# A change to a kernel

A Trainium2 kernel in raw Bass. Each change is traced through the code before it is run; then its result is given, and at the end why.

## The inputs

From the reference program:

~~~python
D_MODEL = 1024
BATCH = 1
SEQ = 512
DEPTH = 1
SSM_WIDTH = 512
SSM_GROUP = 16
SSM_GROUPS = SSM_WIDTH // SSM_GROUP
SSM_STATE = 64
DT_MIN = 0.001
DT_MAX = 0.1
N_HEADS = 8
N_KV_HEADS = 2
HEAD_DIM = 64
Q_PER_KV = N_HEADS // N_KV_HEADS
ATTN_WIDTH = N_HEADS * HEAD_DIM
KV_WIDTH = N_KV_HEADS * HEAD_DIM
WINDOW = 128
BLOCK = 128
SPLITS = (SSM_WIDTH,
          SSM_WIDTH + ATTN_WIDTH,
          SSM_WIDTH + ATTN_WIDTH + KV_WIDTH,
          SSM_WIDTH + ATTN_WIDTH + 2 * KV_WIDTH,
          SSM_WIDTH + ATTN_WIDTH + 2 * KV_WIDTH + D_MODEL)
IN_COLS = SSM_WIDTH + ATTN_WIDTH + 2 * KV_WIDTH + 2 * D_MODEL
N_GROUPS = 4
EXPERTS_PER_GROUP = 4
N_EXPERTS = N_GROUPS * EXPERTS_PER_GROUP
TOP_K = 2
D_EXPERT = 256
EPS = 1e-6
NEG = -1e30
kernel_name = "hybrid_s5_swa_sink_hmoe"
~~~

The reference program's inputs, by name, type and shape:

~~~text
x: float32 [1, 512, 1024]
norm_mix: float32 [1, 1024]
w_in: float32 [1, 1024, 3328]
ssm_lam_re: float32 [1, 32, 64]
ssm_lam_im: float32 [1, 32, 64]
ssm_log_dt: float32 [1, 32]
ssm_b_re: float32 [1, 32, 64, 16]
ssm_b_im: float32 [1, 32, 64, 16]
ssm_c_re: float32 [1, 32, 16, 64]
ssm_c_im: float32 [1, 32, 16, 64]
ssm_d: float32 [1, 512]
w_ssm_glu_val: float32 [1, 512, 1024]
w_ssm_glu_gate: float32 [1, 512, 1024]
q_norm: float32 [1, 64]
k_norm: float32 [1, 64]
attn_sinks: float32 [1, 8]
w_attn_up: float32 [1, 512, 1024]
w_out: float32 [1, 1024, 1024]
norm_ffn: float32 [1, 1024]
w_coarse: float32 [1, 1024, 4]
w_fine: float32 [1, 1024, 16]
w_expert_up: float32 [1, 16, 1024, 512]
w_expert_down: float32 [1, 16, 256, 1024]
~~~

## The kernel

This version passes the check below. Parts that the changes do not touch are left out, as marked.

~~~python
import math
from contextlib import ExitStack
import concourse.bass as bass
from concourse import mybir
F32 = mybir.dt.float32
F32R = mybir.dt.float32r
I32 = mybir.dt.int32
U32 = mybir.dt.uint32
ALU = mybir.AluOpType
ACT = mybir.ActivationFunctionType
AX_X = mybir.AxisListType.X
P = 128
# ... lines 13 to 16 left out
HIDE = 1e30
GELU_IN = math.sqrt(2.0 / math.pi)
GELU_CUBE = 0.044715
def hybrid_layer(nc, x, norm_mix, w_in, lam_re, lam_im, log_dt, b_re, b_im, c_re, c_im, d_skip,
                 w_glu_val, w_glu_gate, q_norm, k_norm, sinks, w_attn_up, w_out, norm_ffn,
                 w_coarse, w_fine, w_up, w_down, out):
    SEQ, D = x.shape[1], x.shape[2]
# ... lines 24 to 27 left out
    GROUPS, STATE = lam_re.shape[1], lam_re.shape[2]
# ... lines 29 to 33 left out
    TCH = 2 * GCH
    HEADS, HD = sinks.shape[1], q_norm.shape[1]
    KVH = 2
    QPK = HEADS // KVH
# ... lines 38 to 47 left out
    NQ = TT * KVH
# ... lines 49 to 52 left out
    with ExitStack() as ctx:
        def sb(name, shape, dt=F32):
            return ctx.enter_context(nc.sbuf_tensor(name, shape, dt))
        def sem(name):
            return ctx.enter_context(nc.semaphore(name))
        SLOT = DC * 512
# ... lines 59 to 61 left out
        sizes = dict(raw=2 * PIECE, pair=4 * PIECE, ht=2 * SLOT, uz=CT_ * 512, qy=4 * 512, gs=SLOT, ga=SLOT, u4=ST * CH,
                     att=3 * 1024, v=TT * KW, kt=KVH * SEQ, rot=4 * SPC * CH // 2, ssm=max(SSM_FLOATS, 4 * DOWN + 6 * 256))
# ... lines 64 to 66 left out
        arenas = [sb("arena_front", [P, n_front]), sb("arena_back", [P, sum(sizes.values()) - n_front])]
# ... lines 68 to 71 left out
        def part(name, start, size, /, **dims):
            o = at[name] + start
            v = arenas[0][:, o:o + size] if name in front else arenas[1][:, o - n_front:o - n_front + size]
            if dims:
                v = v.rearrange("row (%s) -> row %s" % (" ".join(dims), " ".join(dims)),
                                **{k: d for k, d in list(dims.items())[1:]})
            return v
        def rounded(name, where, start, shape):
            return nc.alloc_sbuf_tensor_at(name, shape, F32R, offset=arena_at + 4 * (at[where] + start))
        raw = [part("raw", s * PIECE, PIECE) for s in range(2)]
        places = [("pair", 0), ("pair", 2 * PIECE), ("ht", 0), ("ht", 2 * PIECE)]
        split = rounded("split", "pair", 0, [P, 2, 2, 2, PIECE])
        q_split = rounded("q_split", "gs", 0, [P, 2, 2, PIECE])
# ... lines 85 to 87 left out
        h_high = rounded("h_high", "ht", 0, [P, DC, SEQ])
        h_low = rounded("h_low", "ht", SLOT, [P, DC, SEQ])
        m_high = rounded("m_high", "gs", 0, [P, DC, SEQ])
        m_low = rounded("m_low", "ga", 0, [P, DC, SEQ])
        down = [part("ssm", s * DOWN, DOWN, k=2, n=D) for s in range(2)]
        up_high = [rounded(f"up_high{s}", "gs", s * SLOT, [P, SLOT]) for s in range(2)]
        down_high = [rounded(f"down_high{s}", "ssm", (2 + s) * DOWN, [P, DOWN]) for s in range(2)]
        down_low = [rounded(f"down_low{s}", "ssm", s * DOWN, [P, DOWN]) for s in range(2)]
        x_in = part("gs", 0, SLOT, t=TT, d=D)
        xn = part("ga", 0, SLOT, t=TT, d=D)
        mix_gain = part("qy", 0, D)
        ffn_gain = part("kt", 0, D)
        x2 = part("uz", 0, SLOT, t=TT, d=D)
        ts_gate = part("gs", 0, SLOT, m=DC, t=SEQ)
        ta_gate = part("ga", 0, SLOT, m=DC, t=SEQ)
        uT = part("uz", 0, CT_ * 512, c=CT_, j=SUB, n=CH)
        zT = part("uz", 0, CT_ * 512, c=CT_, t=SEQ)
        qT = part("qy", 0, 4 * 512, h=4, t=SEQ)
        u4 = part("u4", 0, ST * CH, s=ST, n=CH)
        qk_raw = [part("att", 512 * i, 512, h=HEADS, d=HD) for i in range(2)]
        qk_sq = [part("att", 1024 + 512 * i, 512, h=HEADS, d=HD) for i in range(2)]
        qk_nrm = [part("att", 2048 + 512 * i, 512, h=HEADS, d=HD) for i in range(2)]
        v_tok = part("v", 0, TT * KW, t=TT, n=KW)
        kT = part("kt", 0, KVH * SEQ, g=KVH, t=SEQ)
        probs = [part("att", 1024 * i, 1024, h=QPK, k=2 * P) for i in range(2)]
        pT = part("att", 2048, 1024, f=2, h=QPK, q=P)
        def R(i):
            return part("att", i * P, P)[0:ST, :]
# ... lines 116 to 121 left out
        def spart(name, start=0, size=None, /, **dims):
            return part("ssm", ssm[name][0] + start, size or ssm[name][1], **dims)
# ... lines 124 to 133 left out
        xg = [part("raw", D * i, D) for i in range(2)]
        xgT = [part("raw", 2 * D + D * i, D, k=DC, n=P) for i in range(2)]
        xt_high = [rounded("xt_high0", "raw", 2 * D, [P, DC, P]), rounded("xt_high1", "u4", 0, [P, DC, P])]
        xt_low = [rounded("xt_low0", "raw", 3 * D, [P, DC, P]), rounded("xt_low1", "u4", D, [P, DC, P])]
        h2 = [part("u4", D * i, D) for i in range(2)]
        y_out = [part("att", 1280 + D * i, D) for i in range(2)]
        at_high = [rounded(f"at_high{i}", "att", 1280 + 2 * D + 512 * i, [P, 2, P]) for i in range(2)]
        at_low = [rounded(f"at_low{i}", "att", 1280 + 2 * D + 512 * i + 256, [P, 2, P]) for i in range(2)]
        actT = part("att", 1280 + 2 * D, 256, k=2, n=P)
        th_e = [part("ssm", 4 * DOWN + 256 * i, 256) for i in range(2)]
        a1_e = [part("ssm", 4 * DOWN + 512 + 256 * i, 256) for i in range(2)]
        act_e = [part("ssm", 4 * DOWN + 1024 + 256 * i, 256) for i in range(2)]
        pick = [rounded(f"pick{i}", "rot", 512 * i, [P, TT, CAP])[:] for i in range(2)]
        gath = [part("pair", D * i, D) for i in range(2 * TT)]
        ident = sb("ident", [P, P])
# ... lines 149 to 155 stand in the diff
        par_i = sb("par_i", [P, 1], I32)
        par = sb("par", [P, 3])
        half_col = sb("half_col", [P, 16])
        halfpi = sb("halfpi", [P, 1])
        d_col = sb("d_col", [P, CT_])
        qg = sb("qg", [P, 3])
        sink = sb("sink", [P, HEADS])
        ssq = sb("ssq", [P, 2 * TT])
        rstd = sb("rstd", [P, 2 * TT])
        qss = sb("qss", [P, 2 * TT, HEADS])
        qrs = sb("qrs", [P, 2 * TT, HEADS])
        ldt = sb("ldt", [ST, 2, 2])
        prm = sb("prm", [P, 7, ST])
        b_raw = spart("Sre", 0, 512, f=2, s=ST, h=GCH)
        c_raw = spart("Sim", 0, 512, f=2, c=CT_, p=STATE)
        c_exp = part("ga", 0, 1024, f=2, c=CT_, g=2, p=STATE)
        pw = sb("pw", [P, 2, SUB + 1, ST])
        pw_down = sb("pw_down", [P, 2, SUB - 1, ST])
        e1 = sb("e1", [P, 2, 3, ST])
        sc_t = sb("sc_t", [P, 6, ST])
        et = part("rot", 0, 4 * SPC * CH // 2, f=4, s=SPC, n=CH // 2)
        weight_tmp = sb("weight_tmp", [P, SPC, SUB * TCH])
        smx = sb("smx", [P, 2, 6, QPK])
        rw = sb("rw", [P, DC, NG + NE])
        rt = part("att", 0, 12 * TT * NE, f=12, t=TT, e=NE)
        lg = part("att", 768, TT * (NG + NE), t=TT, n=NG + NE)
        rs_ = sb("rs_", [P, 16, TT])
        tg = rounded("tg", "att", 1024, [P, NE, TT, 4])
        pos = sb("pos", [P, NE, TT])
        cnt = sb("cnt", [P, NE])
        flag_f = sb("flag_f", [P, 1])
        flag = sb("flag", [1, 1], I32)
        idx_all = sb("idx_all", [P, NE], U32)
        gate_all = sb("gate_all", [P, NE])
        idx = sb("idx", [P, 2], U32)
        gate = sb("gate", [P, 1])
        dest = sb("dest", [P, 2, TT], U32)
# ... lines 193 to 196 left out
        sc = [bank("sc0"), bank("sc1")]
        mb = [bank("m0"), bank("m1")]
        const_ready = sem("const_ready")
# ... lines 200 to 209 left out
        down_loaded = [sem(f"down_loaded{s}") for s in range(2)]
        sq_done = sem("sq_done")
        var_done = sem("var_done")
        rstd_done = sem("rstd_done")
        xn_done = sem("xn_done")
        pj_full, tp_full = sem("pj_full"), sem("tp_full")
        pj_free = [sem("pj_free0"), sem("pj_free1")]
        tp_free = [sem("tp_free0"), sem("tp_free1")]
        uT_done, u4_loaded = sem("uT_done"), sem("u4_loaded")
# ... lines 219 to 225 stand in the diff
        rows_done, cexp_done, bbd_done = (sem(n) for n in ("rows_done", "cexp_done", "bbd_done"))
        rot_done = sem("rot_done")
        e_done = sem("e_done")
        w1_done, w1T_done, cl_done, toep_done = (sem(n) for n in ("w1_done", "w1T_done", "cl_done", "toep_done"))
        bu_full, bu_read, S_done = sem("bu_full"), sem("bu_read"), sem("S_done")
        y_full, y_evac, z_full, yv_done = (sem(n) for n in ("y_full", "y_evac", "z_full", "yv_done"))
        z_sq, z_arg, z_th, z_done = (sem(n) for n in ("z_sq", "z_arg", "z_th", "z_done"))
        mg_full, mg_act, mg_free, merged_done = (sem(n) for n in ("mg_full", "mg_act", "mg_free", "merged_done"))
        x2_done = sem("x2_done")
# ... lines 235 to 253 left out
        pj_order, tp_order = [], []
        for t in range(TT):
            tp_order += [("h", t, f) for f in range(2)]
        pj_order += [("u", c) for c in range(CT_)]
        tp_order += [("prm",), ("ct", 0), ("ct", 1)]
        for j in range(2 * TT):
            pj_order += [("qkv", j)]
            if j >= 2:
                tp_order += [("qkt", j - 2)]
        tp_order += [("qkt", j) for j in range(2 * TT - 2, 2 * TT)]
        for i in range(2 * DC + 1):
            if i < 2 * DC:
                pj_order += [("gate", i)]
            if i % 4 == 0 and i < 2 * DC:
                tp_order += [("w", i // 4, 0), ("w", i // 4, 1)]
            if i % 4 == 2:
                tp_order += [("k", i // 4)]
            if i % 2 == 1:
                tp_order += [("pt", i // 2, f) for f in range(2 if i // 2 >= KVH else 1)]
            if i % 2 == 0 and i >= 2:
                pj_order += [("av", i // 2 - 1)]
        n_pj, n_tp = len(pj_order), len(tp_order)
        def uses(order, key):
            n = order.index(key)
            return n, n % 2, n // 2
# ... lines 279 to 284 left out
        P_U, P_QKV, P_G, P_M, P_OUT = 0, 2, 5, 5 + DC, 5 + 2 * DC
# ... lines 286 to 293 left out
        ring = [part(name, o, SLOT) for name, o in (places[split_place(P_OUT + e)] for e in range(4))]
        up_low = [rounded(f"up_low{e}", *places[split_place(P_OUT + e)], [P, SLOT]) for e in range(4)]
# ... lines 296 to 315 left out
        def split_high(n):
# ... lines 317 to 319 left out
            elif P_QKV < n < P_G:
                nc.scalar.wait_ge(tp_full, tp_order.index(("ct", 1)) + 1)
# ... lines 322 to 324 left out
            nc.scalar.activation(w_high[split_place(n)][:, 0:z], raw[n % 2][:, 0:z], ACT.Copy).then_inc(high_done, 1)
# ... lines 326 to 350 left out
        def _(sp):
# ... lines 352 to 378 left out
            sp.dma_start(sink[:], sinks[0:1, :].broadcast_to([P, HEADS])).then_inc(small_loaded, 16)
# ... lines 380 to 435 left out
        def _(g):
            n_pool = [0]
            def link(ins):
                n_pool[0] += 1
                ins.then_inc(pool_chain, 1)
                g.wait_ge(pool_chain, n_pool[0])
            g.memset(half_col[:], -0.5).then_inc(const_ready, 1)
            g.memset(halfpi[:], math.pi / 2).then_inc(const_ready, 1)
            link(g.memset(ident[:], 0.0))
            g.affine_select(out=ident[:], in_=ident[:], compare_op=ALU.not_equal, fill=1.0, base=0,
                            pattern=[[-1, P]], channel_multiplier=1).then_inc(const_ready, 1)
            g.iota(par_i[:], pattern=[[0, 1]], base=0, channel_multiplier=1).then_inc(const_ready, 1)
            g.wait_ge(const_ready, 1)
            def inverse_root(dst, src, width, ready, n, done):
                g.wait_ge(ready, n)
                g.tensor_tensor(dst, src, half_col[:, 0:width], ALU.pow).then_inc(done, 1)
            for t in range(TT):
                inverse_root(rstd[:, t:t + 1], ssq[:, t:t + 1], 1, var_done, t + 1, rstd_done)
            split_low(g, 0)
            link(g.memset(ones[:], 1.0))
            g.affine_select(out=before[:], in_=ones[:], compare_op=ALU.is_gt, fill=0.0, base=0,
                            pattern=[[1, P]], channel_multiplier=-1).then_inc(const_ready, 1)
            g.iota(slot_no[:], pattern=[[1, CAP]], base=0, channel_multiplier=0,
                   allow_small_or_imprecise_dtypes=True).then_inc(const_ready, 1)
            g.iota(tok_id[:], pattern=[[P, TT]], base=0, channel_multiplier=1,
                   allow_small_or_imprecise_dtypes=True).then_inc(const_ready, 1)
            g.iota(e_no[:], pattern=[[1, NE]], base=0, channel_multiplier=0,
# ... lines 463 to 474 stand in the diff
                    g.wait_ge(S_done, c)
                g.memset(Ec[:, :, 0:1], 1.0)
                link(g.memset(Es[:, :, 0:1], 0.0))
                g.tensor_copy(Ec[:, :, 1:2], e1[:, 0, 2, s0].rearrange("p (s o) -> p s o", o=1))
                link(g.tensor_copy(Es[:, :, 1:2], e1[:, 1, 2, s0].rearrange("p (s o) -> p s o", o=1)))
                m = 1
                while m < CH // 2:
                    er, ei = Ec[:, :, m:m + 1], Es[:, :, m:m + 1]
                    tq = et[:, :, :, 0:1]
# ... lines 484 to 499 left out
                g.sem_inc(e_done, 1)
            g.wait_ge(rot_done, 1)
            rotations(0)
            for j in range(2 * TT):
                H = KVH if j < TT else HEADS
# ... lines 505 to 512 left out
            def gather(e2, e, n_free):
# ... lines 514 to 517 left out
                g.sem_inc(gather_turn, 1)
# ... lines 519 to 553 left out
            with g.If(over > 0):
                with g.Fori(0, MORE * NE) as b:
                    g.wait_ge(o_idx, b + 1)
                    g.sem_inc(gather_turn, 1)
# ... lines 558 to 574 left out
        def _(act):
# ... lines 576 to 580 left out
            act.activation(ldt[:, 1, :], ldt[:, 0, :], ACT.Exp).then_inc(prm_act, 1)
            act.wait_ge(prm_dve, 1)
            act.activation(R(5), R(2), ACT.Exp).then_inc(prm_act, 1)
            act.activation(R(6), R(2), ACT.Exp, scale=float(SUB)).then_inc(prm_act, 1)
# ... lines 585 to 588 left out
            act.wait_ge(const_ready, 2)
            act.activation(R(7), R(4), ACT.Sin).then_inc(prm_act, 1)
            act.activation(R(8), R(9), ACT.Sin, scale=-1.0, bias=halfpi[0:ST, :]).then_inc(prm_act, 1)
            for n in range(2 * TT):
                t, f = n // 2, n % 2
                m, b, _ = uses(tp_order, ("h", t, f))
                act.wait_ge(tp_full, m + 1)
                act.activation(h_high[:, 4 * f:4 * f + 4, t * P:(t + 1) * P], tp[b][:].rearrange("p (k n) -> p k n", k=4),
                               ACT.Copy).then_inc(h_high_done, 1)
                if n == 1:
                    split_high(0)
            split_high(1)
            for c in range(CT_):
                n, b, _ = uses(pj_order, ("u", c))
                act.wait_ge(pj_full, n + 1)
                act.activation(uT[:, c].rearrange("p j n -> p n j"), pj[b][:].rearrange("p (n j) -> p n j", j=SUB),
                               ACT.Copy).then_inc(pj_free[b], 1)
                act.wait_ge(pj_free[b], uses(pj_order, ("u", c))[2] + 1)
                act.sem_inc(uT_done, 1)
                if c == 2:
                    split_high(2)
            split_high(P_QKV + 1)
            for j in range(2 * TT):
                n, b, _ = uses(pj_order, ("qkv", j))
                W = KW if j < TT else AW
                act.wait_ge(pj_full, n + 1)
                if j >= 2:
                    act.wait_ge(qk_norm, j - 1)
                act.activation(qk_sq[j % 2][:, 0:W // HD, :], pj[b][:, 0:W], ACT.Square).then_inc(qk_evac, 1)
                if j < TT:
                    act.activation(v_tok[:, j, :], pj[b][:, KW:2 * KW], ACT.Copy).then_inc(v_done, 1)
# ... lines 620 to 625 stand in the diff
                act.activation(dst, src, ACT.Copy).then_inc(zy_high, 1)
            for i in range(2 * DC + 1):
                if i < 2 * DC:
                    n, b, used = uses(pj_order, ("gate", i))
                    act.wait_ge(pj_full, n + 1)
                    dst = ts_gate[:, i, :] if i < DC else ta_gate[:, i - DC, :]
                    act.activation(dst, pj[b][:], ACT.Tanh, scale=0.5).then_inc(pj_free[b], 1)
                    if i % 2 == 0:
                        split_high(P_G + 1 + i // 2)
                    act.wait_ge(pj_free[b], used + 1)
                    act.sem_inc(gates_done, 1)
                    if i == 2 * DC - 1:
                        high_zy(0, z_done, CT_ - 1)
                if i % 4 == 0 and i < 2 * DC:
# ... lines 640 to 642 left out
                    for f in range(2):
                        n, b, _ = uses(tp_order, ("w", c, f))
                        act.wait_ge(tp_full, n + 1)
                        act.activation(w1T[:, f], tp[b][:], ACT.Copy).then_inc(tp_free[b], 1)
                        act.wait_ge(tp_free[b], uses(tp_order, ("w", c, f))[2] + 1)
                        act.sem_inc(w1T_done, 1)
                if i % 4 == 2:
                    c = i // 4
                    n, b, _ = uses(tp_order, ("k", c))
                    act.wait_ge(tp_full, n + 1)
# ... lines 653 to 656 left out
                    for j in range(SUB):
                        ins = act.activation(toep[j * TCH:(j + 1) * TCH, :, j * TCH:], kps[:, :, 0:(SUB - j) * TCH], ACT.Copy)
                        ins.then_inc(toep_done if j < SUB - 1 else tp_free[b], 1)
                    act.wait_ge(tp_free[b], uses(tp_order, ("k", c))[2] + 1)
                    act.sem_inc(toep_done, 1)
                if i % 2 == 0 and i >= 2:
                    a = i // 2 - 1
                    n, b, _ = uses(pj_order, ("av", a))
                    act.wait_ge(pj_full, n + 1)
                    blk, kv = a // KVH, a % KVH
                    act.activation(qT[:, 2 * kv:2 * kv + 2, blk * P:(blk + 1) * P],
                                   pj[b][:, 0:2 * P].rearrange("p (h q) -> p h q", h=2), ACT.Copy).then_inc(pj_free[b], 1)
                    act.wait_ge(pj_free[b], uses(pj_order, ("av", a))[2] + 1)
                    act.sem_inc(av_done, 1)
                    if a == NQ - 1:
                        high_zy(2, av_done, NQ)
                if i % 2 == 0 and i < 2 * DC:
# ... lines 674 to 681 stand in the diff
                if i % 2 == 0 and i < 2 * DC:
                    a = i // 2
                    W = 2 * P if a >= KVH else P
                    act.wait_ge(sum_ready, a + 1)
                    for h in range(QPK):
                        act.activation(probs[a % 2][:, h, 0:W], probs[a % 2][:, h, 0:W], ACT.Copy,
                                       scale=smx[:, a % 2, 5, h:h + 1]).then_inc(p_done, 1)
                if i % 4 == 0 and i >= 4:
                    c = i // 4 - 1
# ... lines 691 to 693 left out
                    act.activation(tb[2], tb[2], ACT.Tanh, scale=GELU_IN).then_inc(z_th, 1)
                if i % 2 == 1:
                    a = i // 2
                    if a:
                        act.wait_ge(pj_full, uses(pj_order, ("av", a - 1))[0] + 1)
                    for f in range(2 if a >= KVH else 1):
                        n, b, _ = uses(tp_order, ("pt", a, f))
                        act.wait_ge(tp_full, n + 1)
                        act.activation(pT[:, f], tp[b][:], ACT.Copy).then_inc(tp_free[b], 1)
                        act.wait_ge(tp_free[b], uses(tp_order, ("pt", a, f))[2] + 1)
                        act.sem_inc(pT_done, 1)
                if i % 4 == 3:
                    c = i // 4
                    act.wait_ge(y_full, c + 1)
                    act.activation(tb[0], mb[0][:], ACT.Copy).then_inc(y_evac, 1)
                    if c == CT_ - 1:
                        high_zy(1, av_done, NQ - KVH)
            high_zy(3, z_done, CT_)
            def merged_high(m):
                act.wait_ge(merged_done, m + 1)
                act.activation(m_high[:, m, :], merge_tmp(m)[:, 1, :], ACT.Copy).then_inc(m_high_done, 1)
            for m in range(DC):
# ... lines 716 to 719 left out
                act.activation(merge_tmp(m)[:, 0, :], merge_banks(m)[0][:], ACT.Tanh, scale=0.25).then_inc(mg_act, 1)
# ... lines 721 to 725 left out
            for t in range(TT):
                act.wait_ge(x2_done, NOUT * (t + 1))
                act.activation(part("att", t % 2 * D, D), x2[:, t, :], ACT.Square, accum_out=ssq[:, TT + t:TT + t + 1]).then_inc(sq_done, 1)
# ... lines 729 to 732 left out
                act.activation(h2[t % 2], xg[t % 2], ACT.Copy, scale=rstd[:, TT + t:TT + t + 1]).then_inc(h2_scaled, 1)
                act.wait_ge(h2_scaled, t + 1)
                act.dma_start(h2_rows[t * P:(t + 1) * P, :], h2[t % 2]).then_inc(h2_stored[t], 16)
            def high_up(e4, e, rnd, h):
# ... lines 737 to 740 left out
                act.activation(up_high[e4 % 2][:, half(h)], ring[e4][:, half(h)], ACT.Copy).then_inc(up_high_done, 1)
            def high_down(e4, e, rnd):
# ... lines 743 to 745 left out
                act.activation(down_high[e4 % 2][:], down[e4 % 2].rearrange("p k n -> p (k n)"), ACT.Copy).then_inc(down_high_done, 1)
            def high_rows(e4, e):
                for f in range(2):
                    act.wait_ge(xt_full, e * 2 + (f + 1))
                    act.activation(xt_high[e4 % 2][:, 4 * f:4 * f + 4, :], tp[f][:].rearrange("p (k n) -> p k n", k=4),
                                   ACT.Copy).then_inc(xt_high_done, 1)
            def high_act(e4, e):
                act.wait_ge(at_full, e + 1)
                act.activation(at_high[e4 % 2][:], sc[1][:, 0:2 * P].rearrange("p (k n) -> p k n", k=2), ACT.Copy).then_inc(at_high_done, 1)
            def rows_out(e4, e, n_store):
# ... lines 756 to 759 left out
                for h in range(2):
                    act.activation(y_out[b][:, h * 512:(h + 1) * 512], mb[h][:], ACT.Copy,
                                   scale=gate_all[:, bass.ds(e, 1)]).then_inc(y_scaled, 1)
                act.wait_ge(y_scaled, (e + 1) * 2)
                act.dma_start(y_rows[bass.ds(e * CAP, CAP), :], y_out[b]).then_inc(y_stored[b], 16)
            def step(r, e, rnd, before=True, two_before=True, last=False):
# ... lines 766 to 774 left out
                act.activation(th_e[r % 2], pj[r % 2][:, 0:DE], ACT.Tanh, scale=0.5).then_inc(th_done, 1)
# ... lines 776 to 783 left out
            act.activation(rt[:, 0, :, 0:NG], rt[:, 0, :, 0:NG], ACT.Exp).then_inc(r_act, 1)
            act.wait_ge(r_dve, 2)
            act.activation(rs_[:, 6, :], rs_[:, 6, :], ACT.Exp).then_inc(r_act, 1)
# ... lines 787 to 799 left out
            with act.If(over > 0):
                for b in range(2):
                    act.wait_ge(y_stored[b], 8 * NE)
                with act.Fori(0, MORE) as j:
                    with act.Fori(0, NE) as e:
                        act.wait_ge(o_up, j * NE + e + 1)
                        act.activation(th_e[0], pj[0][:, 0:DE], ACT.Tanh, scale=0.5).then_inc(o_th, 1)
                        act.wait_ge(o_at, j * NE + e + 1)
                        act.activation(actT, sc[1][:, 0:2 * P].rearrange("p (k n) -> p k n", k=2), ACT.Copy).then_inc(o_atd, 1)
                        act.wait_ge(o_dn, j * NE + e + 2)
                        for h in range(2):
                            act.activation(y_out[0][:, h * 512:(h + 1) * 512], mb[h][:], ACT.Copy,
                                           scale=gate[:, 0:1]).then_inc(o_y, 1)
# ... lines 813 to 816 left out
        def _(v):
            n_dve = [0]
            def mark(ins):
                n_dve[0] += 1
                ins.then_inc(dve_chain, 1)
            def settle():
                v.wait_ge(dve_chain, n_dve[0])
            def link(ins):
                mark(ins)
                settle()
            tt, ts, stt = v.tensor_tensor, v.tensor_scalar, v.scalar_tensor_tensor
            def scale_tile(t):
                v.wait_ge(rstd_done, t + 1)
                stt(xn[:, t, :], x_in[:, t, :], rstd[:, t:t + 1], mix_gain, ALU.mult, ALU.mult).then_inc(xn_done, 1)
            def norm2(t):
# ... lines 832 to 835 left out
                if t >= 2:
                    v.wait_ge(h2_scaled, t - 1)
                    v.wait_ge(tp_full, n_tp + 2 * (t - 1))
# ... lines 839 to 842 left out
            def norm2_turned(t):
                if t >= 2:
                    v.wait_ge(lg_full, t - 1)
                for f in range(2):
                    v.wait_ge(tp_full, n_tp + 2 * t + f + 1)
                    v.tensor_copy(xgT[t % 2][:, 4 * f:4 * f + 4, :], tp[f][:].rearrange("p (k n) -> p k n", k=4)
                                  ).then_inc(h2T_done, 1)
            def mean_var(dst, n):
                ts(dst, dst, 1.0 / n, EPS, ALU.mult, ALU.add).then_inc(var_done, 1)
# ... lines 852 to 900 left out
            v.sem_inc(rows_done, 1)
            split_low(v, 1)
            v.wait_ge(const_ready, 4)
# ... lines 904 to 911 left out
            v.sem_inc(cexp_done, 1)
            n, b, used = uses(tp_order, ("prm",))
            v.wait_ge(tp_full, n + 1)
# ... lines 915 to 922 left out
            def cmul(dst, a, b_, tmp):
# ... lines 924 to 928 left out
                mark(tt(dst[0], tmp(0), tmp(1), ALU.subtract))
                mark(tt(dst[1], tmp(2), tmp(3), ALU.add))
# ... lines 931 to 936 left out
            v.sem_inc(rot_done, 1)
# ... lines 938 to 954 left out
            v.sem_inc(bbd_done, 1)
            for gl in range(2):
                ps = slice(gl * STATE, (gl + 1) * STATE)
                cs = slice(gl * GCH, (gl + 1) * GCH)
                mark(tt(Bre[ps, :, cs], bt[0][ps], bt[1][ps], ALU.subtract))
                mark(tt(Bim[ps, :, cs], bt[2][ps], bt[3][ps], ALU.add))
            settle()
            split_low(v, 2)
            for f, dst in enumerate((Cre, Cim)):
                n, b, used = uses(tp_order, ("ct", f))
                v.wait_ge(tp_full, n + 1)
                v.tensor_copy(dst, tp[b][:].rearrange("p (s c) -> p s c", c=TCH)).then_inc(tp_free[b], 1)
# ... lines 967 to 969 left out
            def qk_variance(j):
                H = KVH if j < TT else HEADS
                v.wait_ge(qk_evac, j + 1)
                link(v.tensor_reduce(qss[:, j, 0:H], qk_sq[j % 2][:, 0:H, :], AX_X, ALU.add))
                ts(qss[:, j, 0:H], qss[:, j, 0:H], 1.0 / HD, EPS, ALU.mult, ALU.add).then_inc(qk_var, 1)
            def qk_normalise(j):
                _, b, used = uses(pj_order, ("qkv", j))
# ... lines 977 to 979 left out
                if j < TT:
                    k2 = qk_nrm[j % 2][:, 0:2 * KVH, :].rearrange("p (g r) d -> p g r d", r=2)
                    for r in range(2):
                        mark(tt(k2[:, :, r, :], qk_raw[j % 2][:, 0:2, :], bc(rb[:, 0:2], [P, 2, HD]), ALU.mult))
                else:
                    mark(tt(qk_nrm[j % 2], qk_raw[j % 2], bc(rb, [P, HEADS, HD]), ALU.mult))
                settle()
                v.sem_inc(qk_norm, 1)
            def qk_turned(j):
                n, b, used = uses(tp_order, ("qkt", j))
                v.wait_ge(tp_full, n + 1)
                t = j % TT
                nh = KVH if j < TT else HEADS // 2
                src = tp[b][:, 0:nh * P].rearrange("p (h n) -> p h n", h=nh)
                if j < TT:
                    v.tensor_copy(kT[:, :, t * P:(t + 1) * P], src).then_inc(tp_free[b], 1)
                else:
                    ts(qT[:, :, t * P:(t + 1) * P], src, qg[:, 2:3], None, ALU.mult).then_inc(tp_free[b], 1)
                v.wait_ge(tp_free[b], used + 1)
                v.sem_inc(qT_done, 1)
            def input_weights(c):
                s0 = slice(c * SPC, (c + 1) * SPC)
                if c:
                    v.wait_ge(tp_full, uses(tp_order, ("w", c - 1, 1))[0] + 1)
# ... lines 1004 to 1009 left out
                v.sem_inc(w1_done, 1)
# ... lines 1011 to 1015 left out
            def output_weights(c):
# ... lines 1017 to 1024 left out
                t = [lt(k, SUB) for k in range(4)]
                mark(tt(t[0], cr, a, ALU.mult))
                mark(tt(t[1], cn, b_, ALU.mult))
                mark(tt(t[2], cn, a, ALU.mult))
                mark(tt(t[3], cr, b_, ALU.mult))
                settle()
                mark(tt(CLre[:, :, 1:, :], t[0], t[1], ALU.add))
                mark(tt(CLim[:, :, 1:, :], t[2], t[3], ALU.subtract))
                settle()
                v.sem_inc(cl_done, 1)
# ... lines 1035 to 1054 stand in the diff
                tt(st(2), snk, st(0), ALU.subtract).then_inc(m_ready, 1)
            def softmax_sum(a):
                st = lambda i: smx[:, a % 2, i, :]
                v.wait_ge(exp_done, (QPK + 1) * (a + 1))
                link(tt(st(4), st(4), st(3), ALU.add))
                v.reciprocal(st(5), st(4)).then_inc(sum_ready, 1)
            def scan_tile(c):
                v.wait_ge(bu_full, c + 1)
                v.wait_ge(e_done, c + 1)
                if c:
                    v.wait_ge(z_done, c)
                X, Y = (mb[i][:].rearrange("p (q n) -> p q n", q=SPC) for i in range(2))
# ... lines 1067 to 1071 left out
                v.sem_inc(bu_read, 1)
# ... lines 1073 to 1094 left out
                v.sem_inc(S_done, 1)
            def low_zy(n):
                v.wait_ge(zy_high, n + 1)
                dst, src = zy_parts(h_low)[n]
                tt(dst, src, zy_parts(h_high)[n][0].bitcast(F32), ALU.subtract).then_inc(zy_low, 1)
            def gelu(c):
# ... lines 1101 to 1103 left out
                stt(f1, uc, d_col[:, c:c + 1], mb[1][:], ALU.mult, ALU.add).then_inc(yv_done, 1)
# ... lines 1105 to 1114 left out
                stt(zT[:, c, :].rearrange("p (n j) -> p j n", j=SUB), f2.rearrange("p (j n) -> p j n", j=SUB), 1.0,
# ... lines 1116 to 1149 left out
            def merged_low(m):
# ... lines 1151 to 1153 left out
                v.sem_inc(m_low_done, 1)
            v.wait_ge(gates_done, 2 * DC)
            for m in range(DC):
# ... lines 1157 to 1164 left out
                v.sem_inc(mg_free, 1)
                link(stt(t3[:, 1, :], ts_gate[:, m, :], 1.0, t3[:, 1, :], ALU.add, ALU.mult))
                stt(t3[:, 1, :], t3[:, 1, :], 0.25, t3[:, 2, :], ALU.mult, ALU.add).then_inc(merged_done, 1)
# ... lines 1168 to 1171 left out
            for t in range(TT):
                if t:
                    norm2(t - 1)
                for p_ in range(NOUT):
# ... lines 1176 to 1182 left out
                    else:
                        v.wait_ge(pj_full, n_pj + NOUT * t + p_ // 2 * 2 + 2)
                        got = pj[p_ // 2][:, (1 - p_ % 2) * 256:(2 - p_ % 2) * 256]
                    stt(xs, got, 0.5, xs, ALU.mult, ALU.add).then_inc(x2_done, 1)
# ... lines 1187 to 1190 left out
            v.wait_ge(const_ready, 10)
# ... lines 1192 to 1211 left out
            v.wait_ge(const_ready, 10)
# ... lines 1213 to 1225 left out
            v.sem_inc(r_pe, 1)
# ... lines 1227 to 1247 left out
            def fill_lists(k):
# ... lines 1249 to 1258 left out
                v.tensor_reduce(gate_all[:, lo:hi], got[:, :, 1:3], AX_X, ALU.add).then_inc(idx_done, 1)
# ... lines 1260 to 1278 left out
            def swiglu(e4, e):
                b = e4 % 2
                v.wait_ge(th_done, e + 1)
                stt(a1_e[b], th_e[b], 1.0, pj[b][:, 0:DE], ALU.add, ALU.mult).then_inc(act_done, 1)
                v.wait_ge(act_done, e * 2 + 1)
                stt(act_e[b], a1_e[b], 0.5, pj[b][:, DE:UP_N], ALU.mult, ALU.mult).then_inc(act_done, 1)
# ... lines 1285 to 1320 left out
            with v.If(over > 0):
                for b in range(2):
                    v.wait_ge(y_stored[b], 8 * NE)
                with v.Fori(0, MORE) as j:
                    ts(pos[:], pos[:], float(-CAP), None, ALU.add).then_inc(o_pos, 1)
                    v.wait_ge(o_pos, j + 1)
                    v.sem_inc(gather_turn, 1)
                    with v.Fori(0, NE) as e:
# ... lines 1329 to 1332 left out
                        v.tensor_copy(idx[:, 0:1], sc[0][:, 128:129])
                        v.tensor_reduce(gate[:, 0:1], sc[0][:, 129:131], AX_X, ALU.add).then_inc(o_idx, 1)
# ... lines 1335 to 1339 left out
                        stt(a1_e[0], th_e[0], 1.0, pj[0][:, 0:DE], ALU.add, ALU.mult).then_inc(o_act, 1)
                        v.wait_ge(o_act, (j * NE + e) * 2 + 1)
                        stt(act_e[0], a1_e[0], 0.5, pj[0][:, DE:UP_N], ALU.mult, ALU.mult).then_inc(o_act, 1)
# ... lines 1343 to 1353 left out
        def _(pe):
            def fill(order, frees, key):
                n, b, used = uses(order, key)
# ... lines 1357 to 1359 left out
            pe.wait_ge(const_ready, 3)
            for t in range(TT):
                pe.wait_ge(xn_done, t + 1)
                for f in range(2):
                    b = fill(tp_order, tp_free, ("h", t, f))
                    for k in range(4):
                        ins = pe.transpose(tp[b][:, k * P:(k + 1) * P], xn[:, t, (4 * f + k) * P:(4 * f + k + 1) * P], ident[:])
                    ins.then_inc(tp_full, 1)
            def product(dst, terms, first=True, last=True):
                for i, ((sh, sl), (mh, ml)) in enumerate(terms):
                    pe.matmul(dst, sh, mh, start=first and i == 0, stop=False)
                    pe.matmul(dst, sh, ml, start=False, stop=False)
                    ins = pe.matmul(dst, sl, mh, start=False, stop=last and i == len(terms) - 1)
# ... lines 1373 to 1380 left out
            for c in range(CT_):
# ... lines 1382 to 1384 left out
                b = fill(pj_order, pj_free, ("u", c))
# ... lines 1386 to 1388 left out
                if c == 0:
                    b = fill(tp_order, tp_free, ("prm",))
                    pe.wait_ge(rows_done, 1)
                    for i, src in enumerate((13, 14, 15, 16, 6, 8, 7)):
                        ins = pe.transpose(tp[b][:, i * ST:(i + 1) * ST], R(src), ident[0:ST, 0:ST])
                    ins.then_inc(tp_full, 1)
                if c == 2:
                    pe.wait_ge(cexp_done, 1)
                    for f in range(2):
                        b = fill(tp_order, tp_free, ("ct", f))
                        for g in range(CT_):
                            ins = pe.transpose(tp[b][:, g * P:(g + 1) * P], c_exp[:, f, g].rearrange("p g s -> p (g s)"), ident[:])
                        ins.then_inc(tp_full, 1)
            def turn_qk(j):
                pe.wait_ge(qk_norm, j + 1)
                b = fill(tp_order, tp_free, ("qkt", j))
                for k in range(KVH if j < TT else HEADS // 2):
                    ins = pe.transpose(tp[b][:, k * P:(k + 1) * P],
                                       qk_nrm[j % 2][:, 2 * k:2 * k + 2, :].rearrange("p h d -> p (h d)"), ident[:])
                ins.then_inc(tp_full, 1)
            for j in range(2 * TT):
                b = fill(pj_order, pj_free, ("qkv", j))
                tok = slice(j % TT * P, (j % TT + 1) * P)
                if j < TT:
                    if j == 0:
                        piece_ready(P_QKV)
                    dst, w, at_k = pj[b][:, 0:256], piece_w(P_QKV, k=DC, n=256), lambda w, k: both(w, k, slice(None))
                else:
                    if j == TT:
                        piece_ready(P_QKV + 1)
                        piece_ready(P_QKV + 2)
                    dst = pj[b][:].rearrange("p (s n) -> p s n", s=2)
                    w = [q_split[:, :, f].rearrange("p s (k n) -> p s k n", k=DC) for f in range(2)]
                    at_k = lambda w, k: both(w, slice(None), k, slice(None))
                product(dst, [(both(h_hl, k, tok), at_k(w, k)) for k in range(DC)]).then_inc(pj_full, 1)
                if j >= 2:
                    turn_qk(j - 2)
            def scores(a):
                blk, kv = a // KVH, a % KVH
# ... lines 1428 to 1440 stand in the diff
                pe.wait_ge(p_done, QPK * (a + 1))
                for f in range(2 if blk else 1):
                    b = fill(tp_order, tp_free, ("pt", a, f))
                    for h in range(QPK):
                        ins = pe.transpose(tp[b][:, h * P:(h + 1) * P], probs[a % 2][:, h, f * P:(f + 1) * P], ident[:])
                    ins.then_inc(tp_full, 1)
            n_pt = [0]
            def values(a):
                blk, kv = a // KVH, a % KVH
                nf = 2 if blk else 1
# ... lines 1451 to 1453 left out
                b = fill(pj_order, pj_free, ("av", a))
                ph = pT.rearrange("p f (a b) q -> p f b a q", b=2)
                for odd in range(2):
                    for f in range(nf):
                        ins = pe.matmul(pj[b][odd * HD:(odd + 1) * HD, 0:2 * P].rearrange("p (a q) -> p a q", a=2),
                                        v_tok[:, blk - nf + 1 + f, kv * HD:(kv + 1) * HD], ph[:, f, odd],
                                        start=f == 0, stop=f == nf - 1)
                ins.then_inc(pj_full, 1)
            def turn_input_weights(c):
                pe.wait_ge(w1_done, c + 1)
                for f in range(2):
                    b = fill(tp_order, tp_free, ("w", c, f))
                    for q in range(SPC):
                        ins = pe.transpose(tp[b][:, q * P:(q + 1) * P], w1[:, f, q].rearrange("p i c -> p (i c)"), ident[:])
                    ins.then_inc(tp_full, 1)
            def own_inputs(c):
                pe.wait_ge(cl_done, c + 1)
                b = fill(tp_order, tp_free, ("k", c))
                for q in range(SPC):
                    s = c * SPC + q
                    dst = tp[b][0:TCH, q * P:(q + 1) * P]
                    pe.matmul(dst, Bre[:, s, :], CLre[:, q, 0:SUB, :], start=True, stop=False)
                    ins = pe.matmul(dst, Bim[:, s, :], CLim[:, q, 0:SUB, :], start=False, stop=True)
                ins.then_inc(tp_full, 1)
# ... lines 1478 to 1487 left out
            def chunk_outputs(c):
# ... lines 1489 to 1491 left out
                for q in range(SPC):
                    dst = yb[:, :, q * TCH:(q + 1) * TCH]
                    pe.matmul(dst, u4[:, c * SPC + q, :], toep[:, q, :], start=q == 0, stop=False, skip_group_check=True)
                for q in range(SPC):
                    dst = yb[:, :, q * TCH:(q + 1) * TCH]
                    pe.matmul(dst, Sre[:, q, :], CLre[:, q, 1:, :], start=False, stop=False, skip_group_check=True)
                    ins = pe.matmul(dst, Sim[:, q, :], CLim[:, q, 1:, :], start=False, stop=q == SPC - 1, skip_group_check=True)
                ins.then_inc(y_full, 1)
            def turn_outputs(c):
                pe.wait_ge(y_evac, c + 1)
                yt = tb[0].rearrange("p q n -> p (q n)")
                for j in range(SUB):
                    ins = pe.transpose(mb[1][:, j * P:(j + 1) * P], yt[:, j * P:(j + 1) * P], ident[:])
                ins.then_inc(z_full, 1)
            for i in range(2 * DC + 1):
                if i < 2 * DC:
# ... lines 1508 to 1510 left out
                    b = fill(pj_order, pj_free, ("gate", i))
# ... lines 1512 to 1522 left out
                    chunk_inputs(i // 4)
                if i % 4 == 2:
                    own_inputs(i // 4)
                if i % 2 == 0 and i < 2 * DC:
                    scores(i // 2)
                if i % 2 == 1:
                    if i % 4 == 3:
                        chunk_outputs(i // 4)
                    turn_probs(i // 2)
# ... lines 1532 to 1538 stand in the diff
                piece_ready(P_M + m)
                w = piece_w(P_M + m, f=3, k=4, n=P)
                G, V, A = merge_banks(m)
                early = CT_ - 1 if m == 0 else 0
                if early:
                    pe.wait_ge(zy_low, 1)
                    for f, dst in ((0, G), (1, V)):
                        product(dst[:], [(both(w, f, k, slice(None)), both(h_hl, k, slice(None))) for k in range(early)], last=False)
                for f, dst, k0, done in ((2, A, CT_, 0), (0, G, 0, early), (1, V, 0, early)):
                    if m == 0:
                        pe.wait_ge(zy_low, 3 if f == 2 else 4)
                    product(dst[:], [(both(w, f, k, slice(None)), both(h_hl, k0 + k, slice(None))) for k in range(done, 4)],
                            first=not done).then_inc(mg_full, 1)
            m_hl = (m_high, m_low)
            def turn_norm2(t):
# ... lines 1554 to 1559 left out
                for f in range(2):
                    for k in range(4):
                        ins = pe.transpose(tp[f][:, k * P:(k + 1) * P], xg[t % 2][:, (4 * f + k) * P:(4 * f + k + 1) * P], ident[:])
                    ins.then_inc(tp_full, 1)
            def router(t):
                pe.wait_ge(h2T_done, 2 * (t + 1))
                for k in range(DC):
                    ins = pe.matmul(sc[0][:, t * (NG + NE):(t + 1) * (NG + NE)], xgT[t % 2][:, k, :], rw[:, k, :],
                                    start=k == 0, stop=k == DC - 1)
                ins.then_inc(lg_full, 1)
            for t in range(TT):
                for p_ in range(NOUT):
                    if t == 0:
                        piece_ready(P_OUT + p_)
                    w = piece_w(P_OUT + p_, k=DC, n=256)
                    n = NOUT * t + p_
# ... lines 1576 to 1585 left out
                    elif p_ % 2 == 0:
                        pe.wait_ge(x2_done, n - 1 if n == NOUT else n - 2)
                        w2 = [x[:, p_ // 2].rearrange("p s (k n) -> p s k n", k=DC) for x in (out_high, out_low)]
                        product(pj[p_ // 2][:].rearrange("p (s n) -> p s n", s=2),
                                [(both(m_hl, k, tok), both(w2, slice(None), k, slice(None))) for k in range(DC)]).then_inc(pj_full, 2)
                    if t and p_ == NOUT // 2 - 1:
                        turn_norm2(t - 1)
                    if t and p_ == NOUT - 1:
# ... lines 1594 to 1597 left out
            pe.wait_ge(const_ready, 10)
            flat = lambda i: rt[:, i].rearrange("p t e -> p (t e)")
            pe.matmul(sc[0][:, 0:TT * NE], before[:], flat(6), start=True, stop=False)
            pe.matmul(sc[0][:, 0:TT * NE], ones[:], flat(7), start=False, stop=True).then_inc(lg_full, 1)
# ... lines 1602 to 1606 left out
            def place_list(e):
# ... lines 1608 to 1610 left out
                for t in range(TT):
                    ins = pe.matmul(sc[k % 2][:, c0:c0 + 4], pick[e % 2][:, t, :], tg[:, e, t, :], start=t == 0, stop=t == TT - 1)
                ins.then_inc(idx_full, 1)
            def turn_rows(e4, e, n_rows):
                pe.wait_ge(gathered[e4 % 2], n_rows)
                for f in range(2):
                    if not (isinstance(e, int) and e == 0):
                        pe.wait_ge(xt_done, e * 2 + (f - 1))
                    for k in range(4):
                        ins = pe.transpose(tp[f][:, k * P:(k + 1) * P], xg[e4 % 2][:, (4 * f + k) * P:(4 * f + k + 1) * P], ident[:])
# ... lines 1621 to 1637 left out
            def turn_act(n4, e):
# ... lines 1639 to 1642 left out
                for k in range(2):
                    ins = pe.transpose(sc[1][:, k * P:(k + 1) * P], act_e[e4 % 2][:, k * P:(k + 1) * P], ident[:])
# ... lines 1645 to 1680 left out
            pe.sem_inc(o_dn, 1)
# ... lines 1682 to 1733 left out
~~~

## The check

Each version is built for the chip and then run in the instruction-level simulator with its race detector on. The run must end, and the outputs must be finite and agree with the reference within bounds. A version can fail by a data race, a semaphore race, a deadlock, NaN or inf, wrong values, a read of memory that it has not written, or a refusal by the build. The simulator fills memory that was never written with NaN and refuses most reads of bytes that still belong to an earlier tile.

## Change 1, to the kernel above

~~~diff
--- before.py
+++ after.py
@@ -149,7 +149,9 @@
         before = sb("before", [P, P])
         ones = sb("ones", [P, P])
         slot_no = sb("slot_no", [P, CAP])
-        neg_dist = sb("neg_dist", [P, 2 * P])
+        neg_dist = sb("neg_dist", [P, 2 * P], F32R)
+        dist_raw = part("rot", 0, 2 * P)
+        slope_eye = rounded("slope_eye", "ga", SLOT - HEADS * P, [P, HEADS, P])
         tok_id = sb("tok_id", [P, TT])
         e_no = sb("e_no", [P, NE])
         e_rev = sb("e_rev", [P, NE])
@@ -219,7 +221,8 @@
         qk_evac, qk_var, qk_rstd, qk_norm = sem("qk_evac"), sem("qk_var"), sem("qk_rstd"), sem("qk_norm")
         v_done, qT_done = sem("v_done"), sem("qT_done")
         gates_done = sem("gates_done")
-        sc_full, sc_read, m_ready, exp_done, p_done = (sem(n) for n in ("sc_full", "sc_read", "m_ready", "exp_done", "p_done"))
+        sc_full, m_ready, exp_done, p_done = (sem(n) for n in ("sc_full", "m_ready", "exp_done", "p_done"))
+        slopes_done = sem("slopes_done")
         sum_ready = sem("sum_ready")
         pT_done, av_done = sem("pT_done"), sem("av_done")
         prm_act, prm_dve = sem("prm_act"), sem("prm_dve")
@@ -463,12 +466,13 @@
                    allow_small_or_imprecise_dtypes=True).then_inc(const_ready, 1)
             g.iota(e_rev[:], pattern=[[-1, NE]], base=NE, channel_multiplier=0,
                    allow_small_or_imprecise_dtypes=True).then_inc(const_ready, 1)
-            link(g.iota(neg_dist[:], pattern=[[1, 2 * P]], base=-P, channel_multiplier=-1,
+            link(g.iota(dist_raw, pattern=[[1, 2 * P]], base=-P, channel_multiplier=-1,
                         allow_small_or_imprecise_dtypes=True))
-            link(g.affine_select(out=neg_dist[:], in_=neg_dist[:], compare_op=ALU.is_ge, fill=-HIDE, base=P,
+            link(g.affine_select(out=dist_raw, in_=dist_raw, compare_op=ALU.is_ge, fill=-HIDE, base=P,
                                  pattern=[[-1, 2 * P]], channel_multiplier=1))
-            g.affine_select(out=neg_dist[:], in_=neg_dist[:], compare_op=ALU.is_ge, fill=-HIDE, base=-1,
+            g.affine_select(out=neg_dist[:], in_=dist_raw, compare_op=ALU.is_ge, fill=-HIDE, base=-1,
                             pattern=[[1, 2 * P]], channel_multiplier=-1).then_inc(const_ready, 1)
+            g.wait_ge(const_ready, 10)
             def rotations(c):
                 s0 = slice(c * SPC, (c + 1) * SPC)
                 if c:
@@ -620,6 +624,8 @@
                 act.activation(qk_raw[j % 2][:, 0:W // HD, :], pj[b][:, 0:W], ACT.Copy).then_inc(pj_free[b], 1)
                 if j in SPLITS:
                     split_high(SPLITS[j])
+            for h in range(HEADS):
+                act.activation(slope_eye[:, h, :], ident[:], ACT.Copy, scale=2.0 ** (-8.0 * (h + 1) / HEADS)).then_inc(slopes_done, 1)
             def high_zy(n, ready, count):
                 act.wait_ge(ready, count)
                 dst, src = zy_parts(h_high)[n]
@@ -674,8 +680,10 @@
                     a = i // 2
                     W = 2 * P if a >= KVH else P
                     act.wait_ge(m_ready, 2 * (a + 1))
+                    if a >= 2:
+                        act.wait_ge(tp_full, uses(tp_order, ("pt", a - 2, 1 if (a - 2) >= KVH else 0))[0] + 1)
                     for h in range(QPK):
-                        act.activation(probs[a % 2][:, h, 0:W], probs[a % 2][:, h, 0:W], ACT.Exp,
+                        act.activation(probs[a % 2][:, h, 0:W], sc[h % 2][:, (h // 2) * 2 * P:(h // 2) * 2 * P + W], ACT.Exp,
                                        bias=smx[:, a % 2, 1, h:h + 1],
                                        accum_out=smx[:, a % 2, 4, h:h + 1]).then_inc(exp_done, 1)
                     act.activation(smx[:, a % 2, 3, :], smx[:, a % 2, 2, :], ACT.Exp).then_inc(exp_done, 1)
@@ -1035,20 +1043,12 @@
             def score_max(a):
                 blk, kv = a // KVH, a % KVH
                 W = 2 * P if blk else P
-                p_ = probs[a % 2]
-                k0 = 2 * P - W
-                if a >= 2:
-                    v.wait_ge(tp_full, uses(tp_order, ("pt", a - 2, 1 if (a - 2) >= KVH else 0))[0] + 1)
-                v.wait_ge(const_ready, 10)
                 v.wait_ge(sc_full, a + 1)
-                for h in range(QPK):
-                    slope = 2.0 ** (-8.0 * (kv * QPK + h + 1) / HEADS)
-                    mark(stt(p_[:, h, 0:W], neg_dist[:, k0:], slope,
-                             sc[h % 2][:, (h // 2) * 2 * P:(h // 2) * 2 * P + W], ALU.mult, ALU.add))
+                st = lambda i: smx[:, a % 2, i, :]
+                for b in range(2):
+                    mark(v.tensor_reduce(smx[:, a % 2, 0, b::2], sc[b][:].rearrange("p (h k) -> p h k", h=2)[:, :, 0:W],
+                                         AX_X, ALU.max))
                 settle()
-                v.sem_inc(sc_read, 1)
-                st = lambda i: smx[:, a % 2, i, :]
-                link(v.tensor_reduce(st(0), p_[:, :, 0:W], AX_X, ALU.max))
                 snk = sink[:, kv * QPK:(kv + 1) * QPK]
                 link(tt(st(0), st(0), snk, ALU.max))
                 ts(st(1), st(0), -1.0, None, ALU.mult).then_inc(m_ready, 1)
@@ -1428,13 +1428,16 @@
                 W = 2 * P if blk else P
                 t0 = blk * P
                 pe.wait_ge(qT_done, 2 * TT)
+                pe.wait_ge(const_ready, 10)
+                pe.wait_ge(slopes_done, HEADS)
                 if a:
-                    pe.wait_ge(sc_read, a)
+                    pe.wait_ge(exp_done, (QPK + 1) * a)
                 for h in range(QPK):
                     hh = kv * QPK + h
                     ps = slice((hh % 2) * HD, (hh % 2) * HD + HD)
-                    ins = pe.matmul(sc[h % 2][:, (h // 2) * 2 * P:(h // 2) * 2 * P + W], qT[ps, hh // 2, t0:t0 + P],
-                                    kT[ps, kv, t0 + P - W:t0 + P], start=True, stop=True)
+                    dst = sc[h % 2][:, (h // 2) * 2 * P:(h // 2) * 2 * P + W]
+                    pe.matmul(dst, slope_eye[:, hh, :], neg_dist[:, 2 * P - W:], start=True, stop=False)
+                    ins = pe.matmul(dst, qT[ps, hh // 2, t0:t0 + P], kT[ps, kv, t0 + P - W:t0 + P], start=False, stop=True)
                 ins.then_inc(sc_full, 1)
             def turn_probs(a):
                 blk = a // KVH
@@ -1532,7 +1535,7 @@
                 if i % 2 == 0 and i >= 2:
                     values(i // 2 - 1)
             pe.wait_ge(gates_done, 2 * DC)
-            pe.wait_ge(sc_read, NQ)
+            pe.wait_ge(exp_done, (QPK + 1) * NQ)
             for m in range(DC):
                 if m >= 2:
                     pe.wait_ge(mg_free, m - 1)
~~~

### Trace

1. The hunks in order.
- Tiles: `neg_dist` becomes F32R. New `dist_raw` is "rot" floats 0..255. New `slope_eye` is "ga" floats SLOT-HEADS*P onward.
- Semaphores: `sc_read` goes and `slopes_done` comes.
- Pool: iota and the first select go to `dist_raw`, the last select writes `neg_dist`, then `wait_ge(const_ready, 10)`.
- ACT: eight writes of `slope_eye`. Exp now reads `sc` and writes `probs`, with a new wait on `tp_full`.
- DVE: `score_max` reduces `sc` directly. Its `stt`, its `tp_full` and `const_ready` waits and the `sc_read` increment go.
- PE: `scores` adds a slope matmul per head and waits on `const_ready`, `slopes_done` and `exp_done`. The merge waits on `exp_done`.

2. `dist_raw` in "rot". SUB = 4 follows from `toep` (four blocks of TCH = 32 rows), so CH = 128. With SPC = 4, "rot" is 4*4*64 = 1024 floats, and 256 fit. Could `et` overwrite `dist_raw` before the last select has read it? `rotations(0)` runs on Pool after `g.wait_ge(const_ready, 10)`. Counting increments: half_col, halfpi, ident, par_i (4), before, slot_no, tok_id, e_no, e_rev (9), the last select (10). All are needed, so the select has finished. `pick`, the other printed user of "rot", belongs to the routing phase. Lines 85 to 87, 116 to 121 and 124 to 133 are left out and could name "rot"; nothing else printed does.

3. Mask values. `dist_raw[p,j]` = j-128-p. The first select keeps j <= p+128 and the last keeps j >= p+1, as before. Both linked steps still wait on `pool_chain`. Integers up to 256 survive F32R rounding, and -1e30 only needs to stay huge. The output dtype differs from the input dtype in `affine_select`; the Trainium skill does not say that this is barred, and builder acceptance remains a small residual doubt.

4. `slope_eye` bytes. SLOT = 8*512 = 4096 and HEADS*P = 1024, so it covers "ga" 3072..4095. Overlaps: `xn` for t = 3, and `ta_gate` m = 6 (3072..3583, heads 0..3) and m = 7 (3584..4095, heads 4..7). `c_exp` ends at 1024.
Is `xn` t = 3 still needed when ACT writes? ACT earlier did `act.wait_ge(tp_full, m + 1)` for ("h", 3, 1), so the PE transposes have read it. `ident` is ready by the same route: PE waited `const_ready, 3` before those transposes.

5. Does the gate output destroy slopes that are still in use? ACT writes `ta_gate` m = 6 at i = 14 after `pj_full` of gate 14. On PE, gate 14 is issued before `scores(7)` at i = 14. `scores(7)` has kv = 1, heads 4..7, floats 3584 on, outside m = 6. Heads 0..3 were last read by `scores(6)` at i = 12, before gate 14; matmuls complete in program order (TensorE page of the Trainium skill), so gate 14's increment covers it. m = 7 is written after gate 15, issued after `scores(7)`. The tail placement of the buffer is exactly what makes this safe; both halves are covered.

6. PE accumulation. For a = 0: h = 0 writes sc0 columns 0:128, slope matmul with start=True, then q·k with start=False. h = 1 does the same in sc1, h = 2 in sc0 from column 256. The PSUM page says a start clears the has_written bits of the whole bank. When h = 2 starts, h = 0's pair is already complete, and cleared bits leave data intact. Each group is consecutive within its bank, so q·k adds onto the slope term.
The result is sum over k of slope_eye[k,p]*neg_dist[k,j] = slope*neg_dist[p,j]; the zero products against -1e30 are zeros. The slope 2^-(hh+1) equals the removed `slope`. For blk = 0, `neg_dist[:, 128:]` equals the old `k0:`.

7. Row tiles. Odd heads use rows 64..127 and land in sc1, even heads rows 0..63 in sc0. The skill warns of writes from different row tiles into one bank. The added matmul has K = 128, the whole array, so it shares rows with either half tile and is no disjoint tile running beside it; the two halves still never meet in one bank. Mixing an F32R matmul with an F32 one in a group is two separate instructions, each with matching operands, and both write fp32. No printed rule is broken.

8. Waits of PE. `slopes_done` gets 8 increments after ACT's qkv loop, which needs only earlier PE work. `const_ready` 10 comes from Pool before `rotations(0)`. For a = 1, `exp_done` 5: `turn_probs(0)` at i = 1 already waited `p_done` 4, which ACT issues after exp(0). So a = 1, a = 4 (20) and a = 7 (35) all find the count coming without a cycle. The merge waits for 40, reached by ACT at i = 14. Only ACT increments it, so no other increment can stand in.

9. `score_max`. `sc[b]` viewed [P,2,256], columns 0:W, reduces to [P,2] at `smx[..., 0, b::2]`: heads b and b+2, matching h%2 and h//2. Only written columns are read. `settle()` precedes the max with `snk`. With the DVE `tp_full` wait gone, is `smx` slot a%2 safe? st(1) and st(2) were read by exp(a-2); `sc_full` a+1 implies PE waited `exp_done` 5a, which covers that.

10. The removed DVE `const_ready` wait: `neg_dist` is no longer read there, and the later printed `v.wait_ge(const_ready, 10)` stays for routing constants.

11. Exp. ACT waits `m_ready` 2(a+1), after DVE's bank reads, so DVE and ACT do not meet in sc. PE rewrites sc only after `exp_done`. One PSUM tensor input, SBUF output: legal. Who still reads `probs[a%2]`? For a = 0, `qk_raw` was read by DVE before its `settle()`, hence before `m_ready`; for a = 1, `qk_sq` likewise, since `link` waited. For a = 2, ACT waits on `tp_full` of ("pt",0,0); for a = 7, ("pt",5,1). PE issues those at i = 2a-3, and ACT already evacuated them, so the wait cannot block. st(4) of a-2 was read before `sum_ready`, which ACT has waited for.

12. Weighing. No race, stale read, wrong index or cycle was found. The riskiest access is `slope_eye` under `ta_gate`, closed by ACT's `act.wait_ge(pj_full, n + 1)` for gates 14 and 15 against PE order. The remaining doubts are unseen users of "rot" or the tail of "ga", and the builder's view of the F32R select and the mixed group. The forecast is a pass.

Verdict before the run: it passes the check (chance of passing: 84 in 100).

### Result

The version passed the check. It also gave the right result on a Trainium2 chip.

## Why change 1 passed

A near version read memory that it had not written, or went out of bounds:

~~~text
RuntimeError: Attempt to read data for sbuf tensor slope_eye_71 (id: 35) accessed memory that's potentially conflicting with
  - q_split_50 (line 80, 
~~~

From that version to this one:

~~~diff
--- before.py
+++ after.py
@@ -613,6 +613,4 @@
                     split_high(2)
             split_high(P_QKV + 1)
-            for h in range(HEADS):
-                act.activation(slope_eye[:, h, :], ident[:], ACT.Copy, scale=2.0 ** (-8.0 * (h + 1) / HEADS)).then_inc(slopes_done, 1)
             for j in range(2 * TT):
                 n, b, _ = uses(pj_order, ("qkv", j))
@@ -627,4 +625,6 @@
                 if j in SPLITS:
                     split_high(SPLITS[j])
+            for h in range(HEADS):
+                act.activation(slope_eye[:, h, :], ident[:], ACT.Copy, scale=2.0 ** (-8.0 * (h + 1) / HEADS)).then_inc(slopes_done, 1)
             def high_zy(n, ready, count):
                 act.wait_ge(ready, count)
~~~

`slope_eye` sits at "ga" 3072..4095, and those bytes have an earlier owner. `q_split` starts at "gs" 0 with shape `[P, 2, 2, PIECE]`. The view `k=DC` with 256 columns gives PIECE = 2048, so it is 8192 floats: all of "gs" and all of "ga". The slopes lie in its last quarter, the low part of the second query piece.

PE reads `q_split` for j = 4..7. In this version ACT writes the slopes after its qkv loop, whose j = 7 trip passes `act.wait_ge(pj_full, n + 1)`. PE raises that count with the last product of j = 7, so every `q_split` read is finished, and so are the split writes that precede it.

The near version wrote the slopes before that loop, and its run stopped on a read of `slope_eye` conflicting with `q_split`. Most likely the later low split wrote over the slopes and the score matmul then read them; the message is cut off and does not name the instruction. The deciding rule comes from the code: two names share bytes, so the second may write those bytes only after the first's last read of them. The later owner, `ta_gate`, is held off by the `pj_full` waits of gates 14 and 15.

The trace in hindsight. The forecast was right, but the trace missed the main hazard. Step 4 lists "Overlaps: `xn` for t = 3, and `ta_gate` m = 6" and m = 7, then only `c_exp`. `q_split`, 2*2*2048 = 8192 floats from "gs" 0, also covers the slopes and is alive until the product of j = 7. Step 4 rests the write of the slopes only on an older wait on ("h", 3, 1), which would have held in the failing near version too.

Step 5 correctly closes the overlap with `ta_gate`. Step 12 counts the tail of "ga" as a doubt over "unseen users", yet `q_split` is printed. It also calls `slope_eye` under `ta_gate` the riskiest access, where the overlap with `q_split` was the one that decided. The pass settles the builder's acceptance of the F32R select and of the mixed group. Step 2 rested partly on left-out lines about "rot".

To carry over. When a new tile is placed over an arena by offset, compute the extent of every printed name that starts in an earlier part, since it may run across the boundary, and find the wait that follows its last read before the new tile's first write.
